# A change to a kernel

A Trainium2 kernel in Tile. Each change is traced through the code before it is run; then its result is given, and at the end why.

## The inputs

From the reference program:

~~~python
D_MODEL = 1024
BATCH = 1
SEQ = 1024
DEPTH = 1
PLE_DIM = 256
CONV_HEADS = 8
CONV_HEAD_DIM = 64
CONV_WIDTH = CONV_HEADS * CONV_HEAD_DIM
CONV_K = 3
MLA_HEADS = 8
Q_LORA = 256
KV_LORA = 128
QK_NOPE = 64
QK_ROPE = 32
V_HEAD = 64
MLA_WIDTH = MLA_HEADS * V_HEAD
D_MIX = CONV_WIDTH + MLA_WIDTH
D_IN = 3 * CONV_WIDTH + Q_LORA + KV_LORA + QK_ROPE
D_FF = 2816
FFN_CONV_K = 3
Q_BLOCK = 128
ROPE_THETA = 10000.0
EPS = 1e-6
kernel_name = "hybrid_shortconv_mla_convffn_ple"
_first_inputs = setup_inputs
_narrow_inputs = setup_inputs
~~~

The reference program's inputs, by name, type and shape:

~~~text
x: float32 [1, 1024, 1024]
p: float32 [1, 1, 1024, 256]
norm_mix_g: float32 [1, 1024]
w_in: float32 [1, 1024, 1952]
conv_w: float32 [1, 3, 512]
q_norm_g: float32 [1, 256]
w_uq: float32 [1, 256, 768]
kv_norm_g: float32 [1, 128]
w_ukv: float32 [1, 128, 1024]
w_o: float32 [1, 1024, 1024]
norm_ffn_g: float32 [1, 1024]
w_up: float32 [1, 1024, 5632]
ffn_conv_w: float32 [1, 3, 5632]
ffn_conv_b: float32 [1, 5632]
w_down: float32 [1, 2816, 1024]
ple_norm_g: float32 [1, 1024]
w_ple_gate: float32 [1, 1024, 1024]
w_ple_proj: float32 [1, 256, 1024]
final_norm_g: float32 [1024]
~~~

## The kernel

This version passes the check below.

~~~python
from contextlib import ExitStack
import concourse.bass as bass
import concourse.tile as tile
from concourse import mybir
from concourse._compat import with_exitstack
F32 = mybir.dt.float32
FR = mybir.dt.float32r
I32 = mybir.dt.int32
AF = mybir.ActivationFunctionType
ALU = mybir.AluOpType
AX = mybir.AxisListType
P = 128
S = 1024
D = 1024
H = 8
NC_ = D // P
NFF = 22
EPS = 1e-6
SCALE = 96.0 ** -0.5
GROUPS = [4, 4, 4, 4, 3, 3]
V_MIX, V_FFN, V_PLE, V_FIN, V_Q, V_KV, V_CW, V_FW, V_FB = 0, 8, 16, 24, 32, 34, 35, 47, 179
NV = 223
U_CONV, U_OC, U_OM, U_UP, U_GATE, U_PROJ = 0, 12, 16, 20, 64, 72
@with_exitstack
def tile_block(ctx, tc, xT, pT, wlat, wun, wdn, wuq, wukv, vecs, cst, out):
    nc = tc.nc
    mm = nc.tensor.matmul
    act = nc.scalar.activation
    tt = nc.vector.tensor_tensor
    ptt = nc.gpsimd.tensor_tensor
    stt = nc.vector.scalar_tensor_tensor
    ctx.enter_context(tc.manual_schedule(engines={mybir.EngineType.PE}))
    def pool(name, side, bufs=1):
        st = ExitStack()
        p = st.enter_context(tc.tile_pool(name=name, bufs=bufs, side=side, reuse_waits="tile"))
        return p, st.close
    const, const_done = pool("const", "left")
    wp, wp_done = pool("wp", "left", 2)
    tmp, tmp_done = pool("tmp", "left", 4)
    ps = ctx.enter_context(tc.tile_pool(name="ps", bufs=2, space=bass.MemoryType.PSUM))
    dram = ctx.enter_context(tc.tile_pool(name="dram", bufs=1, space=bass.MemoryType.DRAM))
    f = lambda t: t.bitcast(F32)
    HALF = [slice(0, 512), slice(512, 1024)]
    tpool = [tmp]
    def ft(dt=F32, shape=None):
        return tpool[0].tile(shape or [P, S], dt, name="tmp")
    def big():
        return ps.tile([P, S], F32, name="big")
    def small():
        return ps.tile([P, 512], F32, name="small", bufs=4)
    def halves(p):
        return [p[:, s] for s in HALF]
    def pieces(acc):
        if isinstance(acc, list):
            return [(acc[i], HALF[i]) for i in range(2)]
        return [(acc, slice(0, S))]
    clock = [0.0]
    later = []
    def defer(us, fn):
        later.append((clock[0] + us, len(later), fn))
    def tick(us):
        clock[0] += us
        while True:
            due = [x for x in later if x[0] <= clock[0]]
            if not due:
                return
            x = min(due)
            later.remove(x)
            x[2]()
    def flush():
        while later:
            x = min(later)
            later.remove(x)
            x[2]()
    vec = const.tile([P, NV], F32, name="vec")
    nc.scalar.dma_start(out=vec, in_=vecs)
    ident = const.tile([P, P], F32, name="ident")
    ones = const.tile([P, 1], F32, name="ones")
    nc.vector.memset(ones, 1.0)
    eps = const.tile([P, 1], F32, name="eps")
    nc.vector.memset(eps, EPS)
    onesr = const.tile([P, P], FR, name="onesr")
    nc.vector.memset(f(onesr), 1.0)
    def vc(i):
        return vec[:, i:i + 1]
    def load_raw(src, n=1024, eng=None):
        raw = wp.tile([P, n], F32, name="wraw", bufs=3)
        (eng or nc.sync).dma_start(out=raw, in_=src)
        return raw
    def load_unit(src, n=1024):
        raw = load_raw(src, n)
        wh = wp.tile([P, n], FR, name="whi")
        wl = wp.tile([P, n], FR, name="wlo")
        act(out=wh, in_=raw, func=AF.Copy)
        ptt(out=wl, in0=raw, in1=f(wh), op=ALU.subtract)
        return wh, wl
    def gemm(acc, wh, wl, xh, xl, first, last, sl=HALF):
        hv = acc if isinstance(acc, list) else halves(acc)
        for p, s in zip(hv, sl):
            mm(p, wh, xh[:, s], start=first, stop=False)
        for p, s in zip(hv, sl):
            mm(p, wh, xl[:, s], start=False, stop=False)
        for p, s in zip(hv, sl):
            mm(p, wl, xh[:, s], start=False, stop=last)
        tick(0.00127 * sum(x.stop - x.start for x in sl))
    def blocks(acc, w, base, xh, xl, ks, n):
        for k in ks:
            c = slice((base + k) * P, (base + k) * P + P)
            gemm(acc, w[0][:, c], w[1][:, c], xh[k], xl[k], k == 0, k == n - 1)
    def unit_gemm(u, xh, xl, acc=None):
        w = load_unit(wun[u])
        acc = acc or big()
        blocks(acc, w, 0, xh, xl, range(8), 8)
        return acc
    def rsqrt(y, v, t, square):
        ts = nc.vector.tensor_scalar
        yi = y.bitcast(I32)
        ts(out=yi, in0=v.bitcast(I32), scalar1=1, scalar2=None, op0=ALU.logical_shift_right)
        ts(out=yi, in0=yi, scalar1=-1.0, scalar2=float(0x5F3759DF), op0=ALU.mult, op1=ALU.add)
        for _ in range(3):
            if square is None:
                stt(out=t, in0=y, scalar=-0.5, in1=y, op0=ALU.mult, op1=ALU.mult)
                tt(out=t, in0=t, in1=v, op=ALU.mult)
            else:
                square(out=t, in_=y, func=AF.Square)
                stt(out=t, in0=t, scalar=-0.5, in1=v, op0=ALU.mult, op1=ALU.mult)
            stt(out=y, in0=t, scalar=1.5, in1=y, op0=ALU.add, op1=ALU.mult)
    def rbc(ss, dim, r, wait, then, gap=0.5):
        n = ss.shape[1]
        sh = ft(FR)[:, 0:n]
        sl = ft(FR)[:, 0:n]
        nc.vector.tensor_copy(out=sh, in_=ss)
        tt(out=sl, in0=ss, in1=f(sh), op=ALU.subtract)
        q = ft()[:, 0:n]
        parts = [slice(c, min(c + 512, n)) for c in range(0, n, 512)]
        def part(i):
            s = parts[i]
            p = small()[:, 0:s.stop - s.start]
            mm(p, onesr, sh[:, s], start=True, stop=False)
            mm(p, onesr, sl[:, s], start=False, stop=True)
            act(out=ss[:, s], in_=p, func=AF.Identity, scale=1.0 / dim, bias=eps)
            rsqrt(r[:, s], ss[:, s], q[:, s], act)
            if i + 1 < len(parts):
                defer(gap, lambda: part(i + 1))
            else:
                then(r)
        defer(wait, lambda: part(0))
    def rbc_last(ss, dim, then):
        n = ss.shape[1] // P
        p8 = small()
        for t in range(n):
            mm(p8[:, t:t + 1], ss[:, t * P:t * P + P], ones, start=True, stop=True)
        v, y, t = [const.tile([P, n], F32, name=m) for m in ("rv", "ry", "rt")]
        nc.vector.tensor_scalar(out=v, in0=p8[:, 0:n], scalar1=1.0 / dim, scalar2=EPS, op0=ALU.mult, op1=ALU.add)
        rsqrt(y, v, t, None)
        p = small()[:, 0:n * P]
        for t in range(n):
            mm(p[:, t * P:t * P + P], y[:, t:t + 1].to_broadcast([P, P]), ident, start=True, stop=True)
        then(p)
    def conv3(src, w, bias):
        t = ft()
        if bias is None:
            act(out=t, in_=src, func=AF.Copy, scale=vc(w + 1))
        else:
            act(out=t, in_=src, func=AF.Identity, scale=vc(w + 1), bias=vc(bias))
        stt(out=t[:, 1:S], in0=src[:, 0:S - 1], scalar=vc(w), in1=t[:, 1:S], op0=ALU.mult, op1=ALU.add)
        stt(out=t[:, 0:S - 1], in0=src[:, 1:S], scalar=vc(w + 2), in1=t[:, 0:S - 1], op0=ALU.mult, op1=ALU.add)
        return t
    def split(src, hi, lo, eng=None):
        nc.scalar.copy(out=hi, in_=src)
        (eng or nc.gpsimd).tensor_tensor(out=lo, in0=src, in1=f(hi), op=ALU.subtract)
    def split_gain(x, g, hi, lo):
        act(out=hi, in_=x, func=AF.Copy, scale=g)
        stt(out=lo, in0=x, scalar=g, in1=f(hi), op0=ALU.mult, op1=ALU.subtract)
    def square_acc(ss, x, first, eng=None):
        if first:
            act(out=ss, in_=x, func=AF.Square)
        else:
            q = ft()[:, 0:x.shape[1]]
            act(out=q, in_=x, func=AF.Square)
            (eng or nc.gpsimd).tensor_tensor(out=ss, in0=ss, in1=q, op=ALU.add)
    def times(out_, acc, b):
        for p, s in pieces(acc):
            tt(out=out_[:, s], in0=p, in1=b[:, s], op=ALU.mult)
    latp, lat_done = pool("latp", "left")
    hp, h_done = pool("hp", "right")
    rawp, raw_done = pool("rawp", "right")
    qh = [latp.tile([P, S], FR, name=f"qh{i}") for i in range(2)]
    ql = [latp.tile([P, S], FR, name=f"ql{i}") for i in range(2)]
    kvh = latp.tile([P, S], FR, name="kvh")
    kvl = latp.tile([P, S], FR, name="kvl")
    T = latp.tile([P, S], F32, name="ropet")
    kth = [latp.tile([P, S], FR, name=f"kth{i}") for i in range(3)]
    ktl = [latp.tile([P, S], FR, name=f"ktl{i}") for i in range(3)]
    hh = [hp.tile([P, S], FR, name=f"hh{c}") for c in range(NC_)]
    hl = [hp.tile([P, S], FR, name=f"hl{c}") for c in range(NC_)]
    ss = rawp.tile([P, S], F32, name="ss")
    pq = [big(), big()]
    pkv = [small(), small()]
    pkr = [small(), small()]
    for c in range(NC_):
        raw = load_raw(wlat[c], 448)
        x = ft()
        if c == 0:
            for s in HALF:
                nc.sync.dma_start(out=x[:, s], in_=xT[c][:, s])
        else:
            nc.sync.dma_start(out=x, in_=xT[c])
        if c == 1:
            nc.sync.dma_start(out=ident, in_=cst[:, S:S + P])
        wh = wp.tile([P, 512], FR, name="whi")
        wl = wp.tile([P, 384], FR, name="wlo")
        nc.vector.tensor_copy(out=wh[:, 0:384], in_=raw[:, 0:384])
        nc.vector.tensor_copy(out=wh[:, 448:512], in_=raw[:, 384:448])
        for s in (HALF if c == 0 else [slice(0, S)]):
            split_gain(x[:, s], vc(V_MIX + c), hh[c][:, s], hl[c][:, s])
        tt(out=wl, in0=raw[:, 0:384], in1=f(wh)[:, 0:384], op=ALU.subtract)
        tt(out=wh[:, 384:448], in0=raw[:, 384:448], in1=f(wh)[:, 448:512], op=ALU.subtract)
        square_acc(ss, x, c == 0)
        a, z = c == 0, c == NC_ - 1
        gemm(pq[0], wh[:, 0:128], wl[:, 0:128], hh[c], hl[c], a, z)
        gemm(pq[1], wh[:, 128:256], wl[:, 128:256], hh[c], hl[c], a, z)
        gemm(pkv, wh[:, 256:384], wl[:, 256:384], hh[c], hl[c], a, z)
        for h in range(2):
            mm(pkr[h], wh[:, 384:512], hh[c][:, HALF[h]], start=a, stop=False)
        for h in range(2):
            mm(pkr[h], wh[:, 384:512], hl[c][:, HALF[h]], start=False, stop=z)
        tick(0.87)
    nc.sync.dma_start(out=T, in_=cst[:, 0:S])
    rawq = [rawp.tile([P, S], F32, name=f"rawq{i}") for i in range(2)]
    rawkv = rawp.tile([P, S], F32, name="rawkv")
    rawkr = rawp.tile([P, S], F32, name="rawkr")
    nc.vector.tensor_copy(out=rawq[0], in_=pq[0])
    nc.scalar.copy(out=rawq[1], in_=pq[1])
    krt = ft()
    for h in range(2):
        s = HALF[h]
        nc.scalar.copy(out=rawkv[:, s], in_=pkv[h])
        nc.scalar.copy(out=krt[64:128, s], in_=pkr[h][0:64])
        tt(out=rawkr[64:128, s], in0=pkr[h][64:128], in1=krt[64:128, s], op=ALU.add)
    def lat_norm(rows, dim, g, his, los):
        ssx = ft()
        for i, t in enumerate(rows):
            square_acc(ssx, t, i == 0)
        def then(r):
            for i, t in enumerate(rows):
                stt(out=t, in0=t, scalar=vc(g + i), in1=r, op0=ALU.mult, op1=ALU.mult)
                split(t, his[i], los[i])
        rbc(ssx, dim, rawp.tile([P, S], F32, name="rbc"), 9.0, then)
    r1 = [None]
    def lat_q():
        for t in rawq:
            ptt(out=t, in0=t, in1=r1[0], op=ALU.mult)
        lat_norm(rawq, 256, V_Q, qh, ql)
    def lat_kv():
        ptt(out=rawkv, in0=rawkv, in1=r1[0], op=ALU.mult)
        lat_norm([rawkv], 128, V_KV, [kvh], [kvl])
    def k_split(b, r, c, src):
        act(out=kth[b][r, c], in_=src, func=AF.Copy, scale=SCALE)
        stt(out=ktl[b][r, c], in0=src, scalar=SCALE, in1=f(kth[b])[r, c], op0=ALU.mult, op1=ALU.subtract)
    def lat_kr():
        tt(out=rawkr[64:128], in0=rawkr[64:128], in1=r1[0][64:128], op=ALU.mult)
        tt(out=rawkr[64:128], in0=rawkr[64:128], in1=T[64:128], op=ALU.mult)
        sw = ft()
        nc.scalar.copy(out=sw[64:96], in_=rawkr[96:128])
        nc.scalar.copy(out=sw[96:128], in_=rawkr[64:96])
        tt(out=sw[64:128], in0=sw[64:128], in1=rawkr[64:128], op=ALU.add)
        k_split(0, slice(64, 128), slice(0, S), sw[64:128])
        for i in range(1, 3):
            nc.vector.tensor_copy(out=kth[i][64:128], in_=f(kth[0])[64:128])
            nc.vector.tensor_copy(out=ktl[i][64:128], in_=f(ktl[0])[64:128])
    def set_r1(r):
        r1[0] = r
        defer(12, lat_q)
        defer(36, lat_kr)
        defer(44, lat_kv)
    rbc(ss, D, hp.tile([P, S], F32, name="rbc"), 6.0, set_r1)
    ycp, yc_done = pool("ycp", "left")
    yh, yl = [], []
    for b in range(4):
        pc = unit_gemm(U_CONV + 3 * b, hh, hl)
        t0 = ft()
        times(t0, pc, r1[0])
        pg = unit_gemm(U_CONV + 3 * b + 1, hh, hl)
        ptt(out=t0, in0=t0, in1=r1[0], op=ALU.mult)
        tt(out=t0, in0=pg, in1=t0, op=ALU.mult)
        t1 = conv3(t0, V_CW + 3 * b, None)
        ptt(out=t1, in0=t1, in1=r1[0], op=ALU.mult)
        pb = unit_gemm(U_CONV + 3 * b + 2, hh, hl)
        tt(out=t1, in0=pb, in1=t1, op=ALU.mult)
        a = ycp.tile([P, S], FR, name=f"ych{b}")
        z = ycp.tile([P, S], FR, name=f"ycl{b}")
        split(t1, a, z)
        yh.append(a)
        yl.append(z)
    flush()
    raw_done()
    h_done()
    yp, y_done = pool("yp", "right")
    atp, at_done = pool("atp", "right")
    YH = [yp.tile([P, S], FR, name=f"ymh{i}") for i in range(4)]
    YL = [yp.tile([P, S], FR, name=f"yml{i}") for i in range(4)]
    V = [atp.tile([P, H, P], FR, name=f"v{k}") for k in range(8)]
    kwh = atp.tile([P, 512], FR, name="kwh")
    kwl = atp.tile([P, 512], FR, name="kwl")
    raw = load_raw(wukv)
    vwh = wp.tile([P, 512], FR, name="whi")
    vwl = wp.tile([P, 512], FR, name="wlo")
    nc.scalar.copy(out=vwh, in_=raw[:, 512:1024])
    ptt(out=vwl, in0=raw[:, 512:1024], in1=f(vwh), op=ALU.subtract)
    nc.scalar.copy(out=kwh, in_=raw[:, 0:512])
    ptt(out=kwl, in0=raw[:, 0:512], in1=f(kwh), op=ALU.subtract)
    def v_chunk(k):
        c = slice(k * P, k * P + P)
        p = small()
        mm(p, kvh[:, c], vwh, start=True, stop=False)
        mm(p, kvh[:, c], vwl, start=False, stop=False)
        mm(p, kvl[:, c], vwh, start=False, stop=True)
        p3 = p.rearrange("p (h v) -> p h v", v=64)
        nc.scalar.copy(out=V[k][:, :, 0:64], in_=p3)
        tt(out=V[k][:, :, 64:128], in0=p3, in1=f(V[k])[:, :, 0:64], op=ALU.subtract)
        tick(0.65)
    def k_pair(h, n):
        p = small()
        c = slice(h * 64, h * 64 + P)
        gemm([p], kwh[:, c], kwl[:, c], kvh, kvl, True, True, [HALF[n]])
        for i in range(2):
            k_split((h + i) % 3, slice(0, 64), HALF[n], p[i * 64:i * 64 + 64])
    uq = [None]
    def q_head(h, n):
        if h % 2 == 0 and n == 0:
            uq[0] = load_unit(wuq[h // 2], 512)
        if n == 0:
            qT[h] = [atp.tile([P, S], FR, name=m, bufs=2) for m in ("qth", "qtl")]
        p = small()
        s = HALF[n]
        wh, wl = uq[0]
        for k in range(2):
            c = slice(k * 256 + (h % 2) * P, k * 256 + (h % 2) * P + P)
            gemm([p], wh[:, c], wl[:, c], qh[k], ql[k], k == 0, k == 1, [s])
        q = ft()[:, 0:512]
        tt(out=q, in0=p, in1=T[:, s], op=ALU.mult)
        split(q, qT[h][0][:, s], qT[h][1][:, s])
    qT = {}
    x1d = dram.tile([NC_, P, S], F32, name="x1d")
    for k in range(4):
        v_chunk(k)
    for d in range(NC_):
        if d % 2 == 0:
            w = load_unit(wun[U_OC + d // 2])
        x = ft()
        nc.sync.dma_start(out=x, in_=xT[d])
        p = big()
        blocks(p, w, d % 2 * 4, yh, yl, range(4), 4)
        tt(out=x, in0=p, in1=x, op=ALU.add)
        nc.sync.dma_start(out=x1d[d], in_=x)
        if d < 4:
            v_chunk(4 + d)
        if d in (3, 4):
            k_pair(0, d - 3)
        if d in (5, 6):
            q_head(0, d - 5)
    yc_done()
    ptp, pt_done = pool("ptp", "left", 2)
    E_ = {}
    PT = {}
    def scores(i):
        h = i // 8
        c = slice(i % 8 * P, i % 8 * P + P)
        qa, qz = qT[h]
        ka, kz = kth[h % 3], ktl[h % 3]
        p = big()
        for s in HALF:
            mm(p[:, s], qa[:, c], ka[:, s], start=True, stop=False)
        for s in HALF:
            mm(p[:, s], qa[:, c], kz[:, s], start=False, stop=False)
        for s in HALF:
            mm(p[:, s], qz[:, c], ka[:, s], start=False, stop=True)
        m = const.tile([P, 1], F32, name="mx", bufs=4)
        su = const.tile([P, 1], F32, name="sm", bufs=4)
        nc.vector.tensor_reduce(m, p, AX.X, ALU.max, negate=True)
        e = ft()
        act(out=e, in_=p, func=AF.Exp, bias=m, accum_out=su)
        nc.vector.reciprocal(out=su, in_=su)
        if i % 8 in (0, 2, 3, 5, 6):
            act(out=e, in_=e, func=AF.Copy, scale=su)
        else:
            nc.vector.tensor_scalar(out=e, in0=e, scalar1=su, scalar2=None, op0=ALU.mult)
        E_[i] = e
        tick(1.3)
    def transposes(i):
        if i % 2 == 0:
            PT[i // 2] = (ptp.tile([P, 8, 256], FR, name="pth"), ptp.tile([P, 8, 256], FR, name="ptl"))
        pth, ptl = PT[i // 2]
        e = E_.pop(i)
        qs = slice(i % 2 * P, i % 2 * P + P)
        for g in range(2):
            t = small().rearrange("p (k q) -> p k q", q=P)
            for k in range(4):
                nc.tensor.transpose(t[:, k, :], e[:, (g * 4 + k) * P:(g * 4 + k) * P + P], ident)
            ks = slice(g * 4, g * 4 + 4)
            nc.scalar.copy(out=pth[:, ks, qs], in_=t)
            tt(out=ptl[:, ks, qs], in0=t, in1=f(pth)[:, ks, qs], op=ALU.subtract)
        tick(0.87)
    def values(j):
        h = j // 4
        pth, ptl = PT.pop(j)
        o = small()[:, 0:256]
        for k in range(8):
            if k < 7:
                mm(o, V[k][:, h, :], pth[:, k, :], start=k == 0, stop=False)
            mm(o[0:64], V[k][:, h, 0:64], ptl[:, k, :], start=False, stop=False)
        mm(o, V[7][:, h, :], pth[:, 7, :], start=False, stop=True)
        b = slice(h % 2 * 64, h % 2 * 64 + 64)
        c = slice(j % 4 * 256, j % 4 * 256 + 256)
        y = yp.tile([P, 256], F32, name="yt", bufs=3)
        nc.scalar.copy(out=y[b], in_=o[64:128])
        tt(out=y[b], in0=o[0:64], in1=y[b], op=ALU.add)
        nc.vector.tensor_copy(out=YH[h // 2][b, c], in_=y[b])
        ptt(out=YL[h // 2][b, c], in0=y[b], in1=f(YH[h // 2])[b, c], op=ALU.subtract)
        tick(1.75)
    NT = 8 * H
    scores(0)
    scores(1)
    for i in range(NT):
        h = i // 8
        if i + 2 < NT:
            scores(i + 2)
        transposes(i)
        if i % 2 == 0 and i >= 2:
            values(i // 2 - 1)
        if i % 8 in (0, 1) and h % 2 == 1 and h < H - 1:
            k_pair(h + 1, i % 8)
        if i % 8 in (2, 4) and h < H - 1:
            q_head(h + 1, i % 8 // 2 - 1)
    at_done()
    pt_done()
    lat_done()
    xp, x_done = pool("xp", "left")
    x1 = [xp.tile([P, S], F32, name=f"x{c}") for c in range(NC_)]
    for d in range(NC_):
        nc.sync.dma_start(out=x1[d], in_=x1d[d])
    accs = {}
    ws = {}
    def out_mla(d, ks):
        if d % 2 == 0 and ks[0] == 0:
            ws[d // 2] = load_unit(wun[U_OM + d // 2])
        if d not in accs:
            accs[d] = [small(), small()] if d == 2 else big()
        blocks(accs[d], ws[d // 2], d % 2 * 4, YH, YL, ks, 4)
    out_mla(0, [0, 1, 2])
    out_mla(1, [0, 1, 2])
    values(NT // 2 - 1)
    out_mla(2, [0, 1, 2])
    ss = xp.tile([P, S], F32, name="ss")
    hh = [xp.tile([P, S], FR, name=f"hh{c}") for c in range(NC_)]
    hl = [xp.tile([P, S], FR, name=f"hl{c}") for c in range(NC_)]
    for d in range(NC_):
        out_mla(d, [3] if d < 3 else [0, 1, 2, 3])
        for p, s in pieces(accs[d]):
            tt(out=x1[d][:, s], in0=p, in1=x1[d][:, s], op=ALU.add)
        split_gain(x1[d], vc(V_FFN + d), hh[d], hl[d])
        square_acc(ss, x1[d], d == 0)
    y_done()
    gp, g_done = pool("gp", "right", 6)
    tmpb, tmpb_done = pool("tmpb", "right", 4)
    tpools = [tmp, tmpb]
    cnt = [0]
    r2 = [None]
    pend = []
    def ff_evac(c, j, acc, ab):
        a = ft()
        times(a, acc, r2[0])
        ab.append(conv3(a, V_FW + 3 * (2 * c + j), V_FB + 2 * c + j))
        if j == 0:
            act(out=ab[0], in_=ab[0], func=AF.Silu)
        else:
            g, u = ab
            tt(out=g, in0=g, in1=u, op=ALU.mult)
            a = gp.tile([P, S], FR, name="guh")
            z = gp.tile([P, S], FR, name="gul")
            split(g, a, z)
            done[c] = (a, z)
    def ff_chunk(c):
        ab = []
        tpool[0] = tmpb if c % 2 else tmp
        for j in range(2):
            acc = unit_gemm(U_UP + 2 * c + j, hh, hl, [small(), small()] if c == 1 and j == 0 else None)
            if r2[0] is None:
                pend.append((c, j, acc, ab))
            else:
                ff_evac(c, j, acc, ab)
    def set_r2(r):
        r2[0] = r
        while pend:
            ff_evac(*pend.pop(0))
    ph, wj = [], []
    def prep(src, lst):
        raw = load_raw(src)
        pair = (gp.tile([P, S], FR, name="guh"), gp.tile([P, S], FR, name="gul"))
        split(raw, *pair, nc.vector)
        lst.append(pair)
    done = {}
    rbc(ss, D, xp.tile([P, S], F32, name="rbc"), 9.0, set_r2)
    nxt = 0
    col = 0
    c0 = 0
    for g, n in enumerate(GROUPS):
        last = g == len(GROUPS) - 1
        ahead = c0 + n + 1 if g < len(GROUPS) - 2 else NFF
        while nxt < ahead:
            ff_chunk(nxt)
            nxt += 1
        for d in range(NC_):
            if last and d in (0, 1, 3):
                prep(*[(pT[0], ph), (pT[1], ph), None, (wun[U_PROJ], wj)][d])
            if d % 2 == 0:
                w = load_unit(wdn[:, col:col + 2 * n * P], 2 * n * P)
                col += 2 * n * P
            p = big()
            blocks(p, w, d % 2 * n, [done[c0 + k][0] for k in range(n)], [done[c0 + k][1] for k in range(n)], range(n), n)
            tt(out=x1[d], in0=p, in1=x1[d], op=ALU.add)
            if last:
                if d == 0:
                    ss = xp.tile([P, S], F32, name="ss")
                    hh, hl = [], []
                hh.append(xp.tile([P, S], FR, name=f"hh{d}"))
                hl.append(xp.tile([P, S], FR, name=f"hl{d}"))
                split_gain(x1[d], vc(V_PLE + d), hh[d], hl[d])
                square_acc(ss, x1[d], d == 0)
        c0 += n
    prep(wun[U_PROJ + 1], wj)
    r3 = [None]
    gate_pend = []
    PARTS = [(0, 512), (512, 768), (768, 1024)]
    sf = [xp.tile([P, b - a], F32, name=f"sf{i}") for i, (a, b) in enumerate(PARTS)]
    def gate_evac(i, d, pg, pj):
        a, b = PARTS[i]
        s = slice(a, b)
        g = ft()[:, 0:b - a]
        tt(out=g, in0=pg, in1=r3[0][:, s], op=ALU.mult)
        act(out=g, in_=g, func=AF.Sigmoid)
        tt(out=g, in0=pj, in1=g, op=ALU.mult)
        tt(out=x1[d][:, s], in0=x1[d][:, s], in1=g, op=ALU.add)
        square_acc(sf[i], x1[d][:, s], d == 0, nc.vector)
    def set_r3(r):
        r3[0] = r
        while gate_pend:
            gate_evac(*gate_pend.pop(0))
    def final(i):
        a, b = PARTS[i]
        def run(r):
            def put(d):
                o = x1[d][:, a:b]
                stt(out=o, in0=o, scalar=vc(V_FIN + d), in1=r, op0=ALU.mult, op1=ALU.mult)
                (nc.scalar if b == S and d % 2 else nc.sync).dma_start(out=out[d][:, a:b], in_=o)
            for d in range(NC_):
                if b == S:
                    put(d)
                else:
                    defer(1.0 + 2.2 * d, lambda d=d: put(d))
        return run
    rbc(ss, D, xp.tile([P, S], F32, name="rbc"), 8.0, set_r3)
    for i, (a, b) in enumerate(PARTS):
        s = slice(a, b)
        for d in range(NC_):
            w = load_unit(wun[U_GATE + d])
            if i == 0 and d in (2, 3):
                pg, pj = small(), small()
            else:
                p = big()
                pg, pj = p[:, 0:b - a], p[:, 512:512 + b - a]
            for k in range(2):
                c = slice((d % 4 * 2 + k) * P, (d % 4 * 2 + k) * P + P)
                gemm([pj], wj[d // 4][0][:, c], wj[d // 4][1][:, c], ph[k][0], ph[k][1], k == 0, k == 1, [s])
            for k in range(NC_):
                c = slice(k * P, k * P + P)
                gemm([pg], w[0][:, c], w[1][:, c], hh[k], hl[k], k == 0, k == NC_ - 1, [s])
            if r3[0] is None:
                gate_pend.append((i, d, pg, pj))
            else:
                gate_evac(i, d, pg, pj)
        if b < S:
            rbc(sf[i], D, xp.tile([P, b - a], F32, name="rf"), 5.0, final(i))
        else:
            rbc_last(sf[i], D, final(i))
    flush()
    tmpb_done()
    g_done()
    x_done()
    tmp_done()
    wp_done()
    const_done()
def _constants():
    import numpy as np
    dim = 32
    pos = np.arange(S, dtype=np.float32)
    inv = (np.float32(10000.0) ** (-np.arange(0, dim, 2, dtype=np.float32) / np.float32(dim))).astype(np.float32)
    ang = pos[None, :] * inv[:, None]
    cos, sin = np.cos(ang), np.sin(ang)
    c = np.zeros((P, S + P), np.float32)
    c[0:64, 0:S] = 1.0
    c[64:80, 0:S] = cos
    c[80:96, 0:S] = cos
    c[96:112, 0:S] = -sin
    c[112:128, 0:S] = sin
    c[:, S:] = np.eye(P, dtype=np.float32)
    return c
def kernel(**inputs):
    import numpy as np
    import concourse.bacc as bacc
    from concourse.bass_utils import run_bass_kernel_spmd
    a = {k: np.asarray(v) for k, v in inputs.items()}
    cat = np.concatenate
    def chunks(w):
        return w.reshape(-1, P, w.shape[1])
    def unit(w):
        return np.ascontiguousarray(chunks(w).transpose(1, 0, 2)).reshape(P, -1)
    def units_dk(w, per):
        k, n = w.shape[0] // P, w.shape[1] // P
        t = w.reshape(k, P, n // per, per, P).transpose(2, 1, 3, 0, 4)
        return [t[i].reshape(P, -1) for i in range(n // per)]
    w_in, w_o, w_up, w_dn = a["w_in"][0], a["w_o"][0], a["w_up"][0], a["w_down"][0]
    us = []
    for b in range(4):
        for o in (0, 1024, 512):
            us.append(unit(w_in[:, o + b * P:o + b * P + P]))
    us += units_dk(w_o[0:512], 2)
    us += units_dk(w_o[512:1024], 2)
    for c in range(NFF):
        for o in (0, NFF * P):
            us.append(unit(w_up[:, o + c * P:o + c * P + P]))
    dn = []
    c0 = 0
    for n in GROUPS:
        dn += units_dk(w_dn[c0 * P:(c0 + n) * P], 2)
        c0 += n
    for d in range(NC_):
        us.append(unit(a["w_ple_gate"][0][:, d * P:d * P + P]))
    us += units_dk(a["w_ple_proj"][0], 4)
    def swap(w):
        return cat([w[..., 16:32], w[..., 0:16]], -1)
    kr = w_in[:, 1920:1952]
    wlat = cat([w_in[:, 1536:1952], swap(kr)], 1).reshape(NC_, P, 448)
    uq = a["w_uq"][0].reshape(2, P, H, 96)
    uq = cat([uq, swap(uq[..., 64:96])], -1)
    uq = uq.reshape(2, P, 4, 256).transpose(2, 1, 0, 3).reshape(4, P, 512)
    ukv = a["w_ukv"][0].reshape(P, H, 2, 64).transpose(0, 2, 1, 3).reshape(P, 1024)
    def col(v):
        return v.reshape(-1, P).T
    def convw(w):
        n = w.shape[1] // P
        return w.reshape(3, n, P).transpose(2, 1, 0)
    fw = convw(a["ffn_conv_w"][0]).reshape(P, 2, NFF, 3).transpose(0, 2, 1, 3).reshape(P, -1)
    fb = col(a["ffn_conv_b"][0]).reshape(P, 2, NFF).transpose(0, 2, 1).reshape(P, -1)
    vecs = cat([col(a["norm_mix_g"][0]), col(a["norm_ffn_g"][0]), col(a["ple_norm_g"][0]),
                col(a["final_norm_g"]), col(a["q_norm_g"][0]), col(a["kv_norm_g"][0]),
                convw(a["conv_w"][0]).reshape(P, -1), fw, fb], 1)
    arrs = {
        "xT": a["x"][0].T.reshape(NC_, P, S),
        "pT": a["p"][0, 0].T.reshape(2, P, S),
        "wlat": wlat,
        "wun": np.stack(us),
        "wdn": cat(dn, 1),
        "wuq": uq,
        "wukv": ukv,
        "vecs": vecs,
        "cst": _constants(),
    }
    nc = bacc.Bacc("TRN2", target_bir_lowering=False, num_devices=1, dynamic_dma_scratch_size=1024)
    arrays, args = {}, []
    for k, v in arrs.items():
        v = np.ascontiguousarray(v)
        assert v.dtype == np.float32
        arrays[f"in_{k}_dram"] = v
        args.append(nc.dram_tensor(f"in_{k}_dram", v.shape, F32, kind="ExternalInput").ap())
    args.append(nc.dram_tensor("out_0_dram", (NC_, P, S), F32, kind="ExternalOutput").ap())
    with tile.TileContext(nc, schedule_with_timeline_sim=True) as tc:
        tile_block(tc, *args)
    r = run_bass_kernel_spmd(nc, [arrays], core_ids=[0])
    o = r.results[0]["out_0_dram"]
    return np.ascontiguousarray(o.reshape(D, S).T).reshape(1, S, D)
~~~

## The check

Each version is built for the chip and then run in the instruction-level simulator with its race detector on. The run must end, and the outputs must be finite and agree with the reference within bounds. A version can fail by a data race, a semaphore race, a deadlock, NaN or inf, wrong values, a read of memory that it has not written, or a refusal by the build. The simulator fills memory that was never written with NaN and refuses most reads of bytes that still belong to an earlier tile. Tile gives a tile its slot at its first write; tiles of one tag take their slots in the order in which the code first writes them, while other ready work may be reordered; a deadlock over slots is found when the kernel is built.

## Change 1, to the kernel above

~~~diff
--- before.py
+++ after.py
@@ -112,18 +112,14 @@
         acc = acc or big()
         blocks(acc, w, 0, xh, xl, range(8), 8)
         return acc
-    def rsqrt(y, v, t, square):
+    def rsqrt(y, v, t):
         ts = nc.vector.tensor_scalar
         yi = y.bitcast(I32)
         ts(out=yi, in0=v.bitcast(I32), scalar1=1, scalar2=None, op0=ALU.logical_shift_right)
         ts(out=yi, in0=yi, scalar1=-1.0, scalar2=float(0x5F3759DF), op0=ALU.mult, op1=ALU.add)
         for _ in range(3):
-            if square is None:
-                stt(out=t, in0=y, scalar=-0.5, in1=y, op0=ALU.mult, op1=ALU.mult)
-                tt(out=t, in0=t, in1=v, op=ALU.mult)
-            else:
-                square(out=t, in_=y, func=AF.Square)
-                stt(out=t, in0=t, scalar=-0.5, in1=v, op0=ALU.mult, op1=ALU.mult)
+            act(out=t, in_=y, func=AF.Square)
+            stt(out=t, in0=t, scalar=-0.5, in1=v, op0=ALU.mult, op1=ALU.mult)
             stt(out=y, in0=t, scalar=1.5, in1=y, op0=ALU.add, op1=ALU.mult)
     def rbc(ss, dim, r, wait, then, gap=0.5):
         n = ss.shape[1]
@@ -139,7 +135,7 @@
             mm(p, onesr, sh[:, s], start=True, stop=False)
             mm(p, onesr, sl[:, s], start=False, stop=True)
             act(out=ss[:, s], in_=p, func=AF.Identity, scale=1.0 / dim, bias=eps)
-            rsqrt(r[:, s], ss[:, s], q[:, s], act)
+            rsqrt(r[:, s], ss[:, s], q[:, s])
             if i + 1 < len(parts):
                 defer(gap, lambda: part(i + 1))
             else:
@@ -152,7 +148,11 @@
             mm(p8[:, t:t + 1], ss[:, t * P:t * P + P], ones, start=True, stop=True)
         v, y, t = [const.tile([P, n], F32, name=m) for m in ("rv", "ry", "rt")]
         nc.vector.tensor_scalar(out=v, in0=p8[:, 0:n], scalar1=1.0 / dim, scalar2=EPS, op0=ALU.mult, op1=ALU.add)
-        rsqrt(y, v, t, None)
+        act(out=t, in_=v, func=AF.Sqrt)
+        nc.vector.reciprocal(out=y, in_=t)
+        stt(out=t, in0=y, scalar=-0.5, in1=y, op0=ALU.mult, op1=ALU.mult)
+        tt(out=t, in0=t, in1=v, op=ALU.mult)
+        stt(out=y, in0=t, scalar=1.5, in1=y, op0=ALU.add, op1=ALU.mult)
         p = small()[:, 0:n * P]
         for t in range(n):
             mm(p[:, t * P:t * P + P], y[:, t:t + 1].to_broadcast([P, P]), ident, start=True, stop=True)
@@ -246,7 +246,7 @@
             for i, t in enumerate(rows):
                 stt(out=t, in0=t, scalar=vc(g + i), in1=r, op0=ALU.mult, op1=ALU.mult)
                 split(t, his[i], los[i])
-        rbc(ssx, dim, rawp.tile([P, S], F32, name="rbc"), 9.0, then)
+        rbc(ssx, dim, rawp.tile([P, S], F32, name="rbc"), 20.0, then)
     r1 = [None]
     def lat_q():
         for t in rawq:
@@ -272,8 +272,8 @@
     def set_r1(r):
         r1[0] = r
         defer(12, lat_q)
-        defer(36, lat_kr)
-        defer(44, lat_kv)
+        defer(40, lat_kr)
+        defer(52, lat_kv)
     rbc(ss, D, hp.tile([P, S], F32, name="rbc"), 6.0, set_r1)
     ycp, yc_done = pool("ycp", "left")
     yh, yl = [], []
@@ -304,8 +304,8 @@
     kwh = atp.tile([P, 512], FR, name="kwh")
     kwl = atp.tile([P, 512], FR, name="kwl")
     raw = load_raw(wukv)
-    vwh = wp.tile([P, 512], FR, name="whi")
-    vwl = wp.tile([P, 512], FR, name="wlo")
+    vwh = atp.tile([P, 512], FR, name="vwh")
+    vwl = atp.tile([P, 512], FR, name="vwl")
     nc.scalar.copy(out=vwh, in_=raw[:, 512:1024])
     ptt(out=vwl, in0=raw[:, 512:1024], in1=f(vwh), op=ALU.subtract)
     nc.scalar.copy(out=kwh, in_=raw[:, 0:512])
@@ -416,7 +416,7 @@
         y = yp.tile([P, 256], F32, name="yt", bufs=3)
         nc.scalar.copy(out=y[b], in_=o[64:128])
         tt(out=y[b], in0=o[0:64], in1=y[b], op=ALU.add)
-        nc.vector.tensor_copy(out=YH[h // 2][b, c], in_=y[b])
+        nc.gpsimd.tensor_copy(out=YH[h // 2][b, c], in_=y[b])
         ptt(out=YL[h // 2][b, c], in0=y[b], in1=f(YH[h // 2])[b, c], op=ALU.subtract)
         tick(1.75)
     NT = 8 * H
@@ -540,9 +540,13 @@
         g = ft()[:, 0:b - a]
         tt(out=g, in0=pg, in1=r3[0][:, s], op=ALU.mult)
         act(out=g, in_=g, func=AF.Sigmoid)
+        if b == S and d == NC_ - 1:
+            act(out=const.tile([P, 1], F32, name="warm"), in_=g[:, 0:1], func=AF.Sqrt)
         tt(out=g, in0=pj, in1=g, op=ALU.mult)
         tt(out=x1[d][:, s], in0=x1[d][:, s], in1=g, op=ALU.add)
         square_acc(sf[i], x1[d][:, s], d == 0, nc.vector)
+        if b == S and d < 3:
+            act(out=x1[d][:, s], in_=x1[d][:, s], func=AF.Copy, scale=vc(V_FIN + d))
     def set_r3(r):
         r3[0] = r
         while gate_pend:
@@ -550,15 +554,21 @@
     def final(i):
         a, b = PARTS[i]
         def run(r):
+            if b == S:
+                rs = ft()[:, 0:b - a]
+                nc.scalar.copy(out=rs, in_=r)
             def put(d):
                 o = x1[d][:, a:b]
-                stt(out=o, in0=o, scalar=vc(V_FIN + d), in1=r, op0=ALU.mult, op1=ALU.mult)
+                if b == S and d < 3:
+                    ptt(out=o, in0=o, in1=rs, op=ALU.mult)
+                else:
+                    stt(out=o, in0=o, scalar=vc(V_FIN + d), in1=r, op0=ALU.mult, op1=ALU.mult)
                 (nc.scalar if b == S and d % 2 else nc.sync).dma_start(out=out[d][:, a:b], in_=o)
             for d in range(NC_):
                 if b == S:
                     put(d)
                 else:
-                    defer(1.0 + 2.2 * d, lambda d=d: put(d))
+                    defer(6.0 + 2.4 * d, lambda d=d: put(d))
         return run
     rbc(ss, D, xp.tile([P, S], F32, name="rbc"), 8.0, set_r3)
     for i, (a, b) in enumerate(PARTS):
~~~

### Trace

1. The hunks, in order.
- `rsqrt` loses its `square` argument. Three Newton rounds remain, and the squares run on ScalarE.
- `rbc` calls it with three arguments.
- `rbc_last` uses Sqrt, reciprocal and one Newton round on the `[P, 2]` tiles `rv`, `ry`, `rt`.
- The `lat_norm` wait goes from 9.0 to 20.0.
- `lat_kr` goes from 36 to 40, and `lat_kv` from 44 to 52.
- `vwh`, `vwl` move from `wp` tags `whi`/`wlo` to their own `atp` tags, 2 KiB each.
- The YH copy moves to GpSimd.
- `gate_evac` gains the tile `warm` and a prescale of `x1[d]` for d < 3 in the last part.
- `final` gains `rs`, a Pool multiply, and later puts (6.0 + 2.4d).

2. `rsqrt` and `rbc_last`. No caller still passes four arguments: `part` passes three, and `rbc_last` no longer calls it. With t = sqrt(v) and y = 1/t, `stt` gives -0.5y², `tt` multiplies by v, and the last `stt` gives (t + 1.5)y, which is the Newton step. v is a mean square plus EPS, so it is positive. Every tile is written before it is read. The numbers hold.

3. Space. First-phase peak: wp 12+8+8 = 28 KiB, tmp 16, latp 13·4 = 52, ycp 32, hp 64+4 = 68, rawp 6·4 = 24, together 220 KiB = 225280 bytes. At 32-byte padding const is 896+512+32+32+512+128+128+96 = 2336, plus 32 for `warm`, so 227648. Against 224 KiB (229376) less the 1024 scratch bytes, about 228,200, there are about 550 bytes left. Attention phase: 28+16+52+32, yp 32+3, atp 32+4+4+16 = 56, together 219 KiB plus const, which is below the first phase. The two new tiles fit.

4. The wait of 20.0. Which tmp tiles does it keep alive? `ssx = ft()` is rewritten by `act(out=ss[:, s], in_=p, ...)` in both parts. `sh` and `sl` are read by `mm(p, onesr, sh[:, s], ...)` and `mm(p, onesr, sl[:, s], ...)`, last in part(1). So three of the four tmp slots are held until part(1) has run. The slot of `q` comes only with its first write, in part(0).

5. Clock, counted from the first `rbc(ss, D, ...)` call. A 1024-wide gemm ticks 1.30048, and a unit is 8 ticks. Part(0) is due at 6.0 and fires at tick 5 (6.502). Part(1) is due at 7.002 and fires at tick 6 (7.803), and calls `set_r1`. `defer(12, lat_q)` is due at 19.803. Tick 15 is 19.507, so it fires at tick 16, 20.808, the last gemm of `pg` for b=0. At that point `t0` of b=0 is already written by `times(t0, pc, r1[0])`.

6. tmp slots after `lat_q` is traced: `t0`, `ssx`, the square tile `q` of `square_acc` (freed once it is added), `sh`, `sl`. Once the square tile is released, `t0`, `ssx`, `sh`, `sl` fill all four slots. The next first write is `t` in `conv3(t0, ...)`, later named `t1`. It reads `t0`, so `t0` cannot leave first. It therefore needs the release of `ssx`, `sh` or `sl`, and so the part(1) matmuls on TensorE.

7. When do those matmuls come? Due time of part(0) is 20.808+20 = 40.808. Tick 31 is 40.315 and tick 32 is 41.615, so it fires at the end of `pc` for b=1 (ticks 25 to 32). Part(1) is due at 42.115 and fires at tick 33, 42.916, after the first gemm of `pg` for b=1 has been emitted. TensorE is under `manual_schedule`, so its order is: pb0, pc1, part(0), first gemm of pg1, part(1).

8. Can TensorE get past that gemm? `big` has two slots. pc0 takes A and pg0 takes B.
- pb0 takes A, freed by `times(t0, pc, ...)`.
- pc1 takes B, freed by `tt(out=t0, in0=pg, in1=t0, ...)`, which needs no new tmp tile.
- pg1 needs A or B. A is freed by `tt(out=t1, in0=pb, in1=t1, ...)`, which needs `t1`. B is freed by `times(t0, pc, ...)` of b=1, whose new `t0` comes after `t1` in the tag's order.

So pg1 waits for `t1`, `t1` waits for a tmp slot, and the slot waits for part(1), which stands behind pg1 on TensorE. The cycle is closed.

9. Can reordering undo it? Only work off TensorE may move, and part(1)'s matmuls may not move ahead of pg1. Part(0) runs before pg1, but it leaves the second halves of `sh` and `sl` unread, and its `q` also queues behind `t1`. As a check on the method, with wait 9.0 part(0) fires at tick 23 (29.911) and part(1) at tick 24 (31.212), both within pb0. There `sh` and `sl` are released before pg1 is reached, so the same model passes the old kernel.

10. Later `lat_kr` and `lat_kv` times. They only matter after this cycle. `flush()` precedes `raw_done()`, so no deferred closure outlives rawp.

11. `vwh`/`vwl`: written by the scalar copy and by `ptt`, and read in `v_chunk`, the last at d=3 of the U_OC loop, before `at_done`. The YH copy on Pool has SBUF operands `y[b]` and `YH`, since `yt` is in yp. No PSUM operand reaches Pool.

12. The tail. `warm` reads `g` after Sigmoid, which is not negative. The prescale by `vc(V_FIN + d)` follows `square_acc`, so `sf` sees unscaled values. `rs` is a 256-wide SBUF copy of the PSUM `r`, so the Pool multiply is legal, and gain·x·r is unchanged. For tag `rf` with one buffer, the last put of part 0 fires near 5.2+22.8 = 28.0 after its `rbc`, and the next `rf` is written at about 26.0+5.2 = 31.2, so no old reader follows the new write. Put 7 of part 1 falls to `flush()`, before `x_done()`.

13. Weighing. The tail, the space and the arithmetic close. The 20.0 wait in `lat_norm` makes a slot cycle between tmp (4), `big` (2) and TensorE's fixed order, independent of the schedule of the other engines. It should be reported as a deadlock when the kernel is built, before any value is computed.

Verdict before the run: it deadlocks (chance of passing: 4 in 100).

### Result

The version deadlocked.

~~~text
DeadlockException: Deadlock detected!
Tile tmp_603 (needed by I-604, InstActivation from kernel.py::163) is waiting for a slot of tag 'tmp' (without tag= or offset=, a tile's tag is its name) of pool 'tmp' (bufs=4); all of that tag's slots are held by tmp_531, tmp_590, tmp_596, tmp_597.
Tile big_746 (needed by I-747, InstMatmult from kernel.py::100) is waiting for a slot of tag 'big' (without tag= or offset=, a tile's tag is its name) of pool 'ps' (bufs=2); all of that tag's slots are held by big_614, big_674.
Tile whi_906 (needed by I-908, InstActivation from kernel.py::94) is waiting for a slot of tag 'whi' (without tag= or offset=, a tile's tag is its name) of pool 'wp' (bufs=2); all of that tag's slots are held by whi_742, whi_837.
Tile wraw_1116 (needed by I-1117, InstDMACopy from kernel.py::88) is waiting for a slot of tag 'wraw' (without tag= or offset=, a tile's tag is its name) of pool 'wp' (bufs=3); all of that tag's slots are held by wraw_1056, wraw_904, wraw_961.
If the tiles on a line above must be live at the same time, raise bufs= for their tag or give some of them another tag.
  line 688, in kernel: with tile.TileContext(nc, schedule_with_timeline_sim=True) as tc:
~~~

## Trying a fix

Step 8 found it: tmp_603 is `t` in `conv3`, tmp_531, tmp_590, tmp_596, tmp_597 are `t0`, `ssx`, `sh`, `sl`, and big_746 is pg1 behind big_614, big_674. The 20.0 sets it off; part(1) must be emitted by tick 32.

~~~diff
--- before.py
+++ after.py
@@ -247,5 +247,5 @@
                 stt(out=t, in0=t, scalar=vc(g + i), in1=r, op0=ALU.mult, op1=ALU.mult)
                 split(t, his[i], los[i])
-        rbc(ssx, dim, rawp.tile([P, S], F32, name="rbc"), 20.0, then)
+        rbc(ssx, dim, rawp.tile([P, S], F32, name="rbc"), 14.0, then)
     r1 = [None]
     def lat_q():
~~~

With 14.0, `lat_q` parts are due at 34.808 and fire at ticks 27 and 28, inside pc1, so `sh` and `sl` leave before pg1. `lat_kv` fires at tick 46 and its parts at ticks 57 and 58, inside pg2, whose `big` slot is freed through the already placed `t1` of b=1. Space is unchanged. The remaining risk is a fault in the tail that the deadlock hid; it looks small. Chance of passing: 85 in 100.

The patched version passed the check.

The run confirms that the build now orders the instructions and that the simulator's outputs agree with the reference; the patched version was not run on a chip. The patch cures the fault and gives up 6.0 of the 11.0 added to the `lat_norm` wait. Of the two `lat_q` parts only part(0) is due at 34.808; part(1) is due at 35.613, which is 0.5 after tick 27, and the ticks 27 and 28 stand. By the same count `defer(11, lat_q)` with 20.0 kept would put the parts at ticks 31 and 32; that is untried, and no hunk was tested alone.

## Why change 1 failed

The deciding rule, from the code and the task's slot rules: a slot must not wait on a TensorE instruction issued behind one that needs that slot, directly or through a chain of tiles. TensorE keeps its written order under `manual_schedule`. Before the change the shorter wait protected these lines: both parts were emitted within `pb` of b=0, ahead of the `pg` of b=1 that needs `t1`.

On a chip. The build stops while the instructions are being ordered, so no program exists and nothing reaches a chip.

The trace in hindsight. The verdict before the run was right. Steps 6 to 8 decided it, on the arithmetic of steps 5 and 7, and they hold against the message. The space total of step 3 also recounts to 227648 bytes.

The refusal left the tail, the Pool copy and the arithmetic not run in the failing version. The patched version keeps those lines and passes the simulator, which closes those doubts for the check.

To carry over. When a deferred step's delay is changed, recount at which TensorE instruction it now lands, and list which slots it holds until then; if an instruction ahead of it in the fixed order needs one of those slots through a chain of tiles, the build deadlocks.
